# A change to a kernel

A Trainium2 kernel in Tile. Each change is traced through the code before it is run; then its result is given, and at the end why.

## The inputs

From the reference program:

~~~python
D_MODEL = 1024
BATCH = 1
SEQ = 1024
DEPTH = 1
RWKV_HEAD_DIM = 64
RWKV_DIM = D_MODEL // 2
RWKV_HEADS = RWKV_DIM // RWKV_HEAD_DIM
DECAY_LORA = 64
AAA_LORA = 64
GN_EPS = 64e-5
NSA_HEAD_DIM = 64
NSA_DIM = D_MODEL // 2
NSA_Q_HEADS = NSA_DIM // NSA_HEAD_DIM
NSA_KV_GROUPS = 2
NSA_GROUP_SIZE = NSA_Q_HEADS // NSA_KV_GROUPS
NSA_KV_DIM = NSA_KV_GROUPS * NSA_HEAD_DIM
CMP_BLOCK = 32
CMP_STRIDE = 16
CMP_HIDDEN = 256
SEL_BLOCK = 64
N_SELECT = 16
WINDOW = 512
Q_BLOCK = 128
ROPE_THETA = 500000.0
ROPE_DIM = NSA_HEAD_DIM // 4
MEM_LEN = 256
X_HEADS = 4
X_HEAD_DIM = D_MODEL // X_HEADS
D_FF = 2816
CONV_WIDTH = 3
LN_EPS = 1e-5
ALPHA = (2 * DEPTH) ** 0.25
BETA = (8 * DEPTH) ** -0.25
NEG = -1e30
BIG = 1e30
RWKV_COLS = 3 * RWKV_DIM + DECAY_LORA + AAA_LORA
NSA_COLS = NSA_DIM + 6 * NSA_KV_DIM + 3 * NSA_Q_HEADS
GATE_COLS = 2 * D_MODEL
N_IN = RWKV_COLS + NSA_COLS + GATE_COLS
kernel_name = 'hybrid_rwkv7_nsa_deepnorm_layer'
_first_inputs = setup_inputs
~~~

## The kernel

This version passes the check below. Parts that the changes do not touch are left out, as marked.

~~~python
import math
from contextlib import ExitStack
import numpy as np
import concourse.bass as bass
import concourse.tile as tile
from concourse import mybir
from concourse._compat import with_exitstack
F32 = mybir.dt.float32
F32R = mybir.dt.float32r
AF = mybir.ActivationFunctionType
OP = mybir.AluOpType
AX = mybir.AxisListType
PSUM = bass.MemoryType.PSUM
DRAM = bass.MemoryType.DRAM
P = 128
D = 1024
T = 1024
NT = T // P
HALF = 512
RC = 512
NSA0 = 3 * RC + 128
NSA_COLS = 512 + 6 * 128 + 24
GATE0 = NSA0 + NSA_COLS
FF = 2816
NF = FF // P
CH = 64
NC8 = HALF // CH
MEM = 256
ALPHA = 2.0 ** 0.25
LN_EPS = 1e-5
GN_EPS = 64e-5
DEC = math.exp(-0.5)
NEG = -1e30
X_SCALE = 256.0 ** -0.5
WUNIT = 1120
BRANCHES = (1, 2, 0)
AHEAD = 3
PB = 4
PSPLIT = "ggv"
FILL = (1, 0.9, 0.95, 0.95, 0.95, 0.95, 0.95, 0.95)
FILL0 = 0
PLAN = "mmmmmmmm" "aaaa" "a" "aaaammmm" "mmmmaaaa" "aaaa" "aa" "mmmmaama" "mmaa" "a" "maaammmm" + "aaaam" * 5
LAG = 3
GT = 8
XQ = 3
LC, LS = (2, 2)
GATES1 = (1, 1, 1, 1, 1, 1, 2, 4)
C_ONES = 0
C_GM = 128
C_M16 = 256
C_SCAN = 320
C_COS = C_SCAN + HALF
C_SIN = C_COS + P
C_CAU = C_SIN + P
C_TAIL = C_CAU + P
C_CMP = C_TAIL + P
C_CAUT = C_CMP + T
C_TAILT = C_CAUT + P
C_ANY = C_TAILT + P
C_HOT = C_ANY + 1
C_ID = C_HOT + 3
C_N = C_ID + P
def shape_constants():
# ... lines 64 to 81 left out
    half = 8
    inv = (np.float32(500000.0) ** (-np.arange(half, dtype=np.float32) * np.float32(2.0) / np.float32(16.0))).astype(np.float32)
    for tt in range(NT):
# ... lines 85 to 89 left out
    return c
def bc(ap, n):
    return ap[:, None, :].to_broadcast([ap.shape[0], n, ap.shape[1]])
class Act:
    def __init__(self, new, name, nk=8):
        self.h, self.l = [], []
        for a in range(2):
            self.h.append([new([P, 4, HALF], F32R, f"{name}h{a}{b}") for b in range(nk // 4)])
            self.l.append([new([P, 4, HALF], F32R, f"{name}l{a}{b}") for b in range(nk // 4)])
    def mov(self, k, half):
        return self.h[half][k // 4][:, k % 4, :], self.l[half][k // 4][:, k % 4, :]
    def sta(self, k, tt):
        half, q = divmod(tt, 4)
        s = slice(q * P, q * P + P)
        return self.h[half][k // 4][:, k % 4, s], self.l[half][k // 4][:, k % 4, s]
@with_exitstack
def layer_kernel(ctx: ExitStack, tc, I, out, cst):
    nc = tc.nc
    const = ctx.enter_context(tc.tile_pool(name="const", bufs=1))
    sm = ctx.enter_context(tc.tile_pool(name="sm", bufs=4))
    drp = ctx.enter_context(tc.tile_pool(name="drp", bufs=1, space=DRAM))
    cur = {}
    turn = {}
    def opened(name, side="left"):
        st = ExitStack()
        ctx.callback(st.close)
        return st, st.enter_context(tc.tile_pool(name=name, bufs=1, side=side, reuse_waits="tile"))
    def banks(name, **roles):
        if "psum" in cur:
            cur["psum"][0].close()
        st = ExitStack()
        ctx.callback(st.close)
        cur["psum"] = st, st.enter_context(tc.tile_pool(name=name, bufs=1, space=PSUM, reuse_waits="tile"))
        cur["banks"] = roles
    def stt(shape, dt=F32, name="st"):
        return cur["st"].tile(shape, dt, tag="st", name=name, bufs=cur["nst"])
    def b8(shape, dt=F32, name="b8"):
        if "plan" in cur:
            p, n = cur[next(cur["plan"])]
            return p.tile(shape, dt, tag="a8", name=name, bufs=n)
        return cur["b8"].tile(shape, dt, tag="a8", name=name, bufs=cur["n8"])
    def in_turn(key, xs):
        turn[key] = turn.get(key, -1) + 1
        return xs[turn[key] % len(xs)]
    def bank(role, name):
        b = in_turn(role, cur["banks"][role])
        return cur["psum"][1].tile([P, HALF], F32, tag=f"b{b}", name=name, bufs=1)
    def pg(name="pg"):
        return bank("g", name)
    def pss(name="pss"):
        return bank("s", name)
    def pst(name="pst"):
        return bank("t", name)
    def pso(name="pso"):
        return bank("o", name)
    V, S, G, PE, SP = nc.vector, nc.scalar, nc.gpsimd, nc.tensor, nc.sync
    ident = const.tile([P, P], F32, name="ident")
    SP.dma_start(ident, cst[:, C_ID:C_ID + P])
    _, wa = opened("wa", "right")
    x_scope, xp = opened("xp", "right")
    scope0, p0 = opened("p0")
    cur.update(st=p0, nst=6, b8=p0, n8=3, w=[wa, p0])
    banks("ps0", g=[0, 1, 2, 3], t=[4, 5, 6, 7])
    epsln = const.tile([P, 1], F32, name="epsln")
    V.memset(epsln, LN_EPS)
    epsgn = const.tile([P, 1], F32, name="epsgn")
    V.memset(epsgn, GN_EPS)
    def mm3(o, lh, ll, rh, rl, start, stop):
        PE.matmul(o, lh, rh, start=start, stop=False)
        PE.matmul(o, lh, rl, start=False, stop=False)
        PE.matmul(o, ll, rh, start=False, stop=stop)
    def split(src, h, l):
        S.activation(h, src, AF.Copy)
        V.tensor_sub(l, src, h.bitcast(F32))
    class W:
        def __init__(self, ku):
            self.ku, self.h, self.l = ku, [], []
        def at(self, k, c, m):
            u, q = divmod(k, self.ku)
            return self.h[u][:, q, c:c + m], self.l[u][:, q, c:c + m]
    def wload(pieces, kt=8):
        n = sum(p.shape[1] for p in pieces)
        w = W(min(kt, WUNIT // n))
        for k0 in range(0, kt, w.ku):
            ku = min(w.ku, kt - k0)
            wp = in_turn("w", cur["w"])
            raw = wp.tile([P, ku, n], F32, tag="raw", bufs=1, name="raw")
            h = wp.tile([P, ku, n], F32R, tag="wh", bufs=2, name="wh")
            l = wp.tile([P, ku, n], F32R, tag="wl", bufs=2, name="wl")
            o = 0
            for p in pieces:
                m = p.shape[1]
                SP.dma_start(raw[:, :, o:o + m], p[k0 * P:(k0 + ku) * P].rearrange("(k p) n -> p k n", p=P))
                o += m
            split(raw, h, l)
            w.h.append(h)
            w.l.append(l)
        return w
    def gemmT(o, w, cc, act, half, m=P, nk=8):
        for k in range(nk):
            mm3(o, *w.at(k, cc, m), *act.mov(k, half), k == 0, k == nk - 1)
    def gemmN(o, act, tt, w, cc, n, nk=8):
        for k in range(nk):
            mm3(o, *act.sta(k, tt), *w.at(k, cc, n), k == 0, k == nk - 1)
    def to_T(src, tt, act):
        half, q = divmod(tt, 4)
        for kh in range(2):
            pt = pst("toT").rearrange("p (k t) -> p k t", t=P)
            for k in range(4):
                PE.transpose(pt[:, k, :], src[:, (kh * 4 + k) * P:(kh * 4 + k + 1) * P], ident)
            sl = slice(q * P, q * P + P)
            split(pt, act.h[half][kh][:, :, sl], act.l[half][kh][:, :, sl])
    win = I["w_in"][0]
    x = I["x"][0]
    xT = Act(lambda sh, dt, n: xp.tile(sh, dt, name=n), "xT")
    xts = []
    def x_load(n):
        for _ in range(n):
            tt = len(xts)
            xt = p0.tile([P, D], F32, tag="xt", name="xt", bufs=6)
            SP.dma_start(xt, x[tt * P:(tt + 1) * P, :])
            xts.append(xt)
# ... lines 212 to 214 left out
    NV = 13 + 28 + 44 + 132 + 32
    pv = const.tile([P, NV], F32, name="pv")
# ... lines 217 to 222 left out
    for gi, grp in enumerate(groups):
        n = sum(r for _, r in grp)
        rows = p0.tile([P, P], F32, name=f"rows{gi}")
# ... lines 226 to 239 left out
        pos += n
    def pc(name, i):
        return pv[:, col[name] + i:col[name] + i + 1]
    ya = drp.tile([RC, T], F32, name="ya")
    yb = drp.tile([512, T], F32, name="yb")
    gscr = drp.tile([2048, T], F32, name="gscr")
    rawn = drp.tile([T, NSA_COLS], F32, name="rawn")
    cso = p0.tile([P, 2 * P], F32, name="cso")
    SP.dma_start(cso, cst[:, C_COS:C_CAU])
    def nsa_proj(cc, n, scale, nh, w=None, ahead=lambda tt: None):
        w = w or wload([win[:, NSA0 + cc:NSA0 + cc + n]])
        for tt in range(NT):
# ... lines 252 to 259 left out
            a = p0.tile([P, nh, 16], F32, name="rpa", tag="rpa", bufs=2)
            b = p0.tile([P, nh, 16], F32, name="rpb", tag="rpb", bufs=2)
# ... lines 262 to 267 left out
    KHc = [const.tile([P, 64], F32R, name=f"KHc{g}") for g in range(2)]
    KLc = const.tile([67, 2, 64], F32R, name="KLc")
    VC = const.tile([P, 2, 130], F32R, name="VC")
# ... lines 271 to 274 left out
    def windows(cc, pe):
        blk = b8([P, 16, 2, 63], name="blk")
        for g in range(2):
            ev = p0.tile([P, 4, 2, 64], F32, name="ev", tag="ev", bufs=2)
# ... lines 279 to 291 left out
    def compress(bh, bl, w1, w2, is_k):
        ps = pg("cm")
        for j in range(2):
            w = wload([I[w1][0][j * 1024:(j + 1) * 1024, :]])
            for k in range(8):
                mm3(ps[:126, :256], bh[:, 8 * j + k, :], bl[:, 8 * j + k, :], *w.at(k, 0, 256), j == 0 and k == 0, j == 1 and k == 7)
        hid = stt([P, 256], name="hid")
        S.activation(hid[:126], ps[:126, :256], AF.Gelu_apprx_tanh)
        w2s = sm.tile([P, 2, 64], F32, name="w2s", tag="w2s", bufs=1)
        SP.dma_start(w2s, I[w2][0].rearrange("(j p) d -> p j d", p=P))
        ps = pst("hT").rearrange("p (j i) -> p j i", i=256)
        for j in range(2):
            PE.transpose(ps[:, j, :126], hid[:126, j * P:(j + 1) * P], ident[:126, :126])
        hT = stt([P, 2, 126], name="hT")
        V.tensor_copy(hT, ps[:, :, :126])
        if is_k:
            ps = pst("kc")
            for rw in rows_h:
                for j in range(2):
# ... lines 311 to 322 left out
    kscr = drp.tile([D, MEM], F32, name="kscr")
    vscr = drp.tile([MEM, D], F32, name="vscr")
    memh = p0.tile([P, 8, MEM], F32R, name="memh")
    meml = p0.tile([P, 8, MEM], F32R, name="meml")
    def mem_T():
        for mt in range(2):
            m = p0.tile([P, D], F32, tag="xt", name="mem", bufs=6)
            SP.dma_start(m, I["mem"][0][mt * P:(mt + 1) * P, :])
            for kh in range(2):
                pt = pst("mT").rearrange("p (k t) -> p k t", t=P)
                for k in range(4):
                    PE.transpose(pt[:, k, :], m[:, (kh * 4 + k) * P:(kh * 4 + k + 1) * P], ident)
                ms = slice(mt * P, mt * P + P)
                split(pt, memh[:, kh * 4:kh * 4 + 4, ms], meml[:, kh * 4:kh * 4 + 4, ms])
    def mem_k(j):
        w = wload([I["xa_wk"][0][:, j * 256:(j + 1) * 256]])
        for q in range(2):
            ps = pg("mk")
            for k in range(8):
                mm3(ps[:, :MEM], *w.at(k, q * P, P), memh[:, k], meml[:, k], k == 0, k == 7)
            t = stt([P, MEM], name="mks")
            S.activation(t, ps[:, :MEM], AF.Copy)
            SP.dma_start(kscr[j * 256 + q * P:j * 256 + q * P + P, :], t)
    def mem_v(j):
        w = wload([I["xa_wv"][0][:, j * 256:(j + 1) * 256]])
        for mt in range(2):
            ms = slice(mt * P, mt * P + P)
            ps = pg("mv")
            for k in range(8):
                mm3(ps[:, :256], memh[:, k, ms], meml[:, k, ms], *w.at(k, 0, 256), k == 0, k == 7)
            t = stt([P, 256], name="mvs")
            S.activation(t, ps[:, :256], AF.Copy)
            SP.dma_start(vscr[ms, j * 256:(j + 1) * 256], t)
    nsa_proj(512, 256, 1.0, 2, wkv, lambda tt: to_T(xts[tt], tt, xT))
    for rows, pos, n in rowt:
        pt = pst("pv")
        PE.transpose(pt[:, :n], rows[:n, :], ident[:n, :n])
        V.tensor_copy(pv[:, pos:pos + n], pt[:, :n])
    om = const.tile([P, 17], F32, name="om")
# ... lines 362 to 365 left out
    hbias = const.tile([P, 8], F32, name="hbias")
# ... lines 367 to 385 left out
    gq = list(range(16))
    def gate_parts():
        while gq:
            j = gq.pop(0)
            w = wload([win[:, GATE0 + j * P:GATE0 + (j + 1) * P]])
            for half in range(2):
# ... lines 392 to 396 left out
                t = cur["st"].tile([P, HALF], F32, tag="gst", name="gst", bufs=1)
# ... lines 398 to 401 left out
    def gate_chunk(n=16):
        for _ in range(n):
            next(gates, None)
    scope0.close()
    r_scope, rp = opened("rp")
    cur.update(st=rp, w=[wa])
    banks("ps1", g=[0, 1], s=[2, 3, 6], b=[4], c=[5], o=[7])
    csr = rp.tile([P, C_COS], F32, name="csr")
# ... lines 410 to 412 left out
    lw = rp.tile([P, RC], F32, name="lw")
    SP.dma_start(lw[0:64, :], I["rwkv_w2"][0])
    SP.dma_start(lw[64:128, :], I["rwkv_a2"][0])
    def e2(name):
        return rp.tile([P, HALF], F32, tag="e", name=name, bufs=9)
    def ex(name):
        return rp.tile([P, HALF], F32, tag="ex", name=name, bufs=6)
    def et(name):
        return rp.tile([P, HALF], F32, tag="et", name=name, bufs=3)
    def ey(name):
        return rp.tile([P, HALF], F32, tag="ey", name=name, bufs=2)
    def ew(name):
        return rp.tile([P, HALF], F32, tag="ew", name=name, bufs=2)
    def ec(name):
        return rp.tile([P, HALF], F32, tag="ec", name=name, bufs=4)
    def k4(name, dt=F32):
        return rp.tile([P, NC8, 2, CH], dt, tag="k4", name=name, bufs=12)
    LO = rp.tile([P, T], F32, name="LO")
    def shifted(ps, dst, idx, half, last):
        S.activation(dst, ps, AF.Identity, scale=om[:, idx:idx + 1])
        V.scalar_tensor_tensor(dst[:, 1:HALF], ps[:, 0:HALF - 1], pc("rwkv_mu", idx), dst[:, 1:HALF], op0=OP.mult, op1=OP.add)
        if half == 0:
            V.tensor_copy(last, ps[:, HALF - 1:HALF])
        else:
            V.scalar_tensor_tensor(dst[:, 0:1], last, pc("rwkv_mu", idx), dst[:, 0:1], op0=OP.mult, op1=OP.add)
    def project(w, cc, idx, dsts):
        last = sm.tile([P, 1], F32, name="last", tag="last", bufs=4)
        for half in range(2):
            ps = pg("prj")
            gemmT(ps, w, cc, xT, half)
            shifted(ps, dsts[half], idx, half, last)
    def inv_norm(sq, bank_, tile_, scale, eps):
        ps = bank_("vs")
        for b in range(4):
            PE.matmul(ps[:, 2 * b:2 * b + 2], sq[:, b * P:(b + 1) * P], ones[:, 0:P:64], start=True, stop=True)
        rs = sm.tile([P, 8], F32, name="rs", tag="rs", bufs=2)
# ... lines 449 to 456 left out
        ps = bank_("bc")
# ... lines 458 to 461 left out
    def rwkv_half(hp, half, X):
        Xr, Xk, Xv = X
        AG, CU, ET, E2, E3 = (e2(n) for n in ("AG", "CU", "ET", "E2", "E3"))
        lo = LO[:, half * HALF:(half + 1) * HALF]
        cs_ = slice(hp * P, hp * P + P)
        ps = pss("pw")
        PE.matmul(ps, lw[0:64, cs_], lo[0:64], start=True, stop=True)
        S.activation(E3, ps, AF.Tanh, scale=0.5, bias=hbias[:, hp:hp + 1])
        G.tensor_scalar(E3, E3, 0.5, 0.5, op0=OP.mult, op1=OP.add)
        ps = pss("pa")
        PE.matmul(ps, lw[64:128, cs_], lo[64:128], start=True, stop=True)
        S.activation(AG, ps, AF.Tanh, scale=0.5, bias=hbias[:, 4 + hp:5 + hp])
        G.tensor_scalar(AG, AG, 0.5, 0.5, op0=OP.mult, op1=OP.add)
        r8 = lambda a: a.rearrange("p (c t) -> p c t", t=CH)
        V.tensor_tensor_scan(CU, csr[:, C_SCAN:C_SCAN + HALF], E3, 0.0, op0=OP.mult, op1=OP.add)
        S.activation(ET, CU, AF.Exp, scale=-DEC)
        S.activation(E2, CU, AF.Exp, scale=DEC)
        G.tensor_tensor(E3, CU, E3, op=OP.subtract)
        S.activation(E3, E3, AF.Exp, scale=-DEC)
        TMP, KKN = e2("TMP"), e2("KKN")
        S.activation(TMP, Xk, AF.Square, scale=pc("rwkv_k_k", hp))
        ps = inv_norm(TMP, pss, ew, 64.0, None)
        V.scalar_tensor_tensor(KKN, Xk, pc("rwkv_k_k", hp), ps, op0=OP.mult, op1=OP.mult)
        KP, BH, KH = e2("KP"), e2("BH"), e2("KH")
        S.activation(KP, AG, AF.Identity, scale=pc("rwkv_k_a", hp), bias=om[:, 13 + hp:14 + hp])
        G.tensor_tensor(KP, KP, Xk, op=OP.mult)
        V.tensor_tensor(BH, KKN, AG, op=OP.mult)
        V.tensor_tensor(BH, BH, E2, op=OP.mult)
        V.tensor_tensor(KH, KP, E2, op=OP.mult)
        WC = sm.tile([P, NC8, 1], F32, name="WC", tag="WC", bufs=3)
        G.tensor_copy(WC, r8(ET)[:, :, CH - 1:CH])
        BB, KB_ = e2("BB"), e2("KB")
        wc = r8(ET)[:, :, CH - 1:CH].to_broadcast([P, NC8, CH])
        G.tensor_tensor(r8(BB), r8(BH), wc, op=OP.mult)
        G.tensor_tensor(r8(KB_), r8(KH), wc, op=OP.mult)
        TMP, BV = e2("TMP2"), ec("BV")
        V.scalar_tensor_tensor(TMP, Xr, pc("rwkv_r_k", hp), KP, op0=OP.mult, op1=OP.mult)
        ps = pss("pbo")
        PE.matmul(ps, ones, TMP, start=True, stop=True)
        V.scalar_tensor_tensor(BV, ps, 64.0, Xv, op0=OP.mult, op1=OP.mult)
        AMR = [k4(f"AMR{h}") for h in range(2)]
# ... lines 503 to 505 left out
        GB, KS, SV, ZV = k4("GB"), k4("KS"), k4("SV"), k4("ZV")
# ... lines 507 to 525 left out
        for src, flip, dsts in ((BB, 0, (KS,)), (KB_, 1, (KS,)), (Xv, 1, (ZV, SV))):
# ... lines 527 to 529 left out
            if src is Xv:
                mv = sm.tile([P, 4, 2], F32, name="vm", tag="vm", bufs=2)
# ... lines 532 to 542 left out
        LT = GB[:, :, 0, :]
        d1 = drp.tile([8, NC8, 16, 16], F32, name="d1", tag="d1", bufs=2)
        d2 = drp.tile([2, 8, NC8, 16, 16], F32, name="d2", tag="d2", bufs=2)
# ... lines 546 to 549 left out
        LB = rp.tile([64, 16, 16], F32, name="LB", tag="LB", bufs=1)
        SP.dma_start(LB, d1.rearrange("a c s t -> (a c) s t"))
        DB = rp.tile([64, 2, 16, 16], F32, name="DB", tag="DB", bufs=1)
        G.memset(DB[:, 0], 0.0)
        G.memset(DB[:, 0].rearrange("p a b -> p (a b)")[:, 0:256:17], 1.0)
        tmp = rp.tile([64, 240], F32, name="stmp", tag="stmp", bufs=1)
# ... lines 556 to 561 left out
        UU, DD, EE = r8(et("UU")), r8(et("DD")), r8(ec("EE"))
        QQ = UU
# ... lines 564 to 572 left out
        ps = bank("b", "q1").rearrange("p (c d) -> p c d", d=CH)
# ... lines 574 to 577 left out
        ps = bank("b", "d1").rearrange("p (c d) -> p c d", d=CH)
# ... lines 579 to 585 left out
        ps = bank("b", "e1").rearrange("p (c d) -> p c d", d=CH)
# ... lines 587 to 589 left out
        V.tensor_tensor(EE, EE, ps, op=OP.add)
        ps = bank("b", "q2").rearrange("p (c d) -> p c d", d=CH)
# ... lines 592 to 598 left out
        ps = bank("b", "e2").rearrange("p (c d) -> p c d", d=CH)
# ... lines 600 to 609 left out
        for c in range(NC8):
# ... lines 611 to 613 left out
            XS = sm.tile([P, CH], F32, name="XS", tag="XS", bufs=2)
# ... lines 615 to 630 left out
        Y = ey("Y")
# ... lines 632 to 634 left out
        ps = inv_norm(Y2, pso, ew, 1.0, epsgn)
        V.tensor_tensor(Y, Y, ps, op=OP.mult)
        S.activation(Y, Y, AF.Identity, scale=pc("rwkv_gn_g", hp), bias=pc("rwkv_gn_b", hp))
        G.tensor_tensor(Y, Y, BV, op=OP.add)
        SP.dma_start(ya[hp * P:(hp + 1) * P, half * HALF:(half + 1) * HALF], Y)
    def wc_(a, n=P):
        return win[:, a:a + n]
    def piece(a):
        return wload([wc_(a)]), 0
    project(*piece(3 * RC), 12, [LO[:, 0:HALF], LO[:, HALF:T]])
    S.activation(LO[0:64, :], LO[0:64, :], AF.Tanh)
    Xs, its = {}, {}
    def pre(i):
        hp, half = divmod(i, 2)
        if half == 0:
            Xs[hp] = [[ex(f"X{a}{j}") for j in range(3)] for a in range(2)]
            for j in range(3):
                project(*piece(j * RC + hp * P), j * 4 + hp, [Xs[hp][a][j] for a in range(2)])
        its[i] = rwkv_half(hp, half, Xs[hp][half])
        next(its[i])
# ... lines 655 to 658 left out
        with tc.high_priority(offset=100000):
# ... lines 660 to 664 left out
        for _ in range(GATES1[i]):
# ... lines 666 to 668 left out
    cur.update(st=npl, nst=2, b8=npl, n8=2, w=[wa])
    banks("ps2", s=[0, 1], t=[2, 3, 4], o=[5, 6], g=[7])
    mkr = npl.tile([P, C_ANY - C_CAU], F32R, name="mkr")
    idr = npl.tile([P, P], F32R, name="idr")
    V.tensor_copy(idr, ident)
    flags = npl.tile([P, 4], F32, name="flags")
# ... lines 675 to 678 left out
    KL = npl.tile([67, 2, 2, T], F32R, name="KL")
    for br, cc in enumerate((768, 1024)):
        kl_ = b8([P, NT, P], name="kld")
        G.dma_start(kl_, rawn[:, cc:cc + P].rearrange("(a p) c -> p a c", p=P))
        KHt = npl.tile([P, 2, T], F32R, name=f"KHt{br}")
# ... lines 684 to 696 left out
        VV = npl.tile([P, NT, 2, 129], F32R, name=f"VV{br}")
# ... lines 698 to 705 left out
    def queries(qb):
        qr = stt([P, 4, 2, 64], name="qr")
        src = rawn[qb * P:(qb + 1) * P, 0:512].rearrange("t (g r d) -> g t r d", g=2, r=4)
        for g in range(2):
            SP.dma_start(qr[:, :, g, :], src[g])
        gr = sm.tile([P, 8, 3], F32, name="gr", tag="gr", bufs=3)
        SP.dma_start(gr, rawn[qb * P:(qb + 1) * P, 1280:1304].rearrange("t (h c) -> t h c", c=3))
        S.activation(gr, gr, AF.Exp, scale=-1.0)
        V.tensor_scalar(gr, gr, 1.0, None, op0=OP.add)
# ... lines 715 to 717 left out
        ps = pst("qT").rearrange("p (r t) -> p r t", t=P)
        for r in range(4):
            PE.transpose(ps[:, r, :], qr[:, r].rearrange("p g d -> p (g d)"), ident)
        Q = npl.tile([P, 8, P], F32R, tag="q", bufs=2, name="Q")
# ... lines 722 to 728 left out
    def span(qb, br):
        lo = max(0, qb - 4) if br == 2 else 0
        return lo, 1 if br == 0 else qb + 1 - lo
    nms = [npl.tile([P, 4, 67], F32R, name=f"nm{i}") for i in range(2)]
    for t_ in nms:
        V.memset(t_.bitcast(F32), 0.0)
    def maxima(qb, g, Q, Q2):
        pad = in_turn("nm", nms)
        nm = pad[:, :, 64:67]
        for br in (1, 2, 0):
# ... lines 739 to 742 left out
            if nk > HALF:
                part = sm.tile([P, 2, 4], F32, name="part", tag="part", bufs=3)
# ... lines 745 to 770 left out
        ps = pst("row")
# ... lines 772 to 775 left out
    def weights(qb, g, br, kb, Q, Q2):
        lo, nb = span(qb, br)
        kw = P if br else 64
        ks = slice((lo + kb) * P, (lo + kb + 1) * P)
        kh, kl = (KHs[br - 1][:, g, ks], KL[:, br - 1, g, ks]) if br else (KHc[g], KLc[:, g, :])
# ... lines 781 to 790 left out
        hl = npl.tile([P, 4, P], F32R, tag="ph", bufs=PB, name="ph")
        h = hl[:kw]
        l = npl.tile([P, 4, P], F32R, tag="pl", bufs=PB, name="pl") if br else hl[64:128]
        e = npl.tile([P, 4, P], F32, tag="pe", bufs=3, name="pe")[:kw]
# ... lines 795 to 801 left out
    LTURN = [G.tensor_tensor if c == "g" else V.tensor_tensor for c in PSPLIT]
    def values(qb, g, br, kb, h, l, po, gr, O):
        lo, nb = span(qb, br)
# ... lines 805 to 819 left out
        t = npl.tile([65, HALF], F32, name="po1", tag="po1", bufs=2)
# ... lines 821 to 823 left out
    def combined(qb, g, br, t, gr, O):
        ps = pst("poT")[:, 0:260].rearrange("p (r n) -> p r n", n=65)
        for r in range(4):
            PE.transpose(ps[:, r, :], t[:, r * P:(r + 1) * P], ident[0:65, 0:65])
        rs = sm.tile([P, 4], F32, name="prs", tag="prs", bufs=4)
# ... lines 829 to 832 left out
        o = d if first else npl.tile([P, 4, 64], F32, name="po2", tag="po2", bufs=2)
# ... lines 834 to 838 left out
    def stored(qb, O):
        ps = pst("oT")
        for k in range(4):
            PE.transpose(ps[:, k * P:(k + 1) * P], O[:, 2 * k:2 * k + 2, :].rearrange("p h d -> p (h d)"), ident)
        t = stt([P, 4, P], name="o1")
        S.activation(t, ps.rearrange("p (k t) -> p k t", t=P), AF.Copy)
        cur["upper"] = qb <= 4
        S.dma_start(yb[:, qb * P:(qb + 1) * P].rearrange("(k p) t -> p k t", p=P), t)
    macc = []
    def y_load(src, half, y, new):
        for k in range(4):
            t = new([P, HALF], name="yld")
            SP.dma_start(t, src[k * P:(k + 1) * P, half * HALF:(half + 1) * HALF])
            split(t, y.h[half][0][:, k], y.l[half][0][:, k])
    def y_act(yp):
        return Act(lambda sh, dt, n: yp.tile(sh, dt, tag=n, bufs=1, name=n), "y", nk=4)
    def gate_load(i, k, half, new):
        gt = new([P, HALF], name="gl")
        (S if i else SP).dma_start(gt, gscr[i * D + k * P:i * D + (k + 1) * P, half * HALF:(half + 1) * HALF])
        return gt
    def fillers():
# ... lines 860 to 863 left out
        ml = lambda sh, name: npl.tile(sh, F32, tag="ml", bufs=2, name=name)
        y = y_act(yp)
        macc.extend([yp.tile([P, 4, HALF], F32, name=f"macc{a}{b}") for b in range(2)] for a in range(2))
        for half in range(2):
# ... lines 868 to 907 left out
    def fill(n):
        owed[0] += n
        while owed[0] >= 1:
            next(more, None)
            owed[0] -= 1
    qs = {NT - 1: queries(NT - 1)}
    outs = {}
    def blocks(qb, g):
        if g == 0:
            outs[qb] = npl.tile([P, 8, 64], F32, tag="O", bufs=2, name="O")
        Q, Q2, gr = qs[qb]
        for br in BRANCHES:
            po = pso("po")
            for kb in range(span(qb, br)[1]):
                pend.append((qb, g, br, kb, *weights(qb, g, br, kb, Q, Q2), po, gr, outs[qb]))
                if len(pend) > AHEAD:
                    values(*pend.pop(0))
                yield
    pend = []
    items = [(qb, g) for qb in reversed(range(NT)) for g in range(2)]
    for _ in maxima(NT - 1, 0, *qs[NT - 1][:2]):
# ... lines 929 to 936 left out
        for z, _ in enumerate(blocks(qb, g)):
# ... lines 938 to 941 left out
        for _ in gen:
# ... lines 943 to 948 left out
    ml = lambda sh, name: npl.tile(sh, F32, tag="ph", bufs=PB, name=name)
    loaded = False
    while True:
        if not loaded and "yb" in cur:
            y_load(yb, 0, cur["yb"], ml)
            loaded = True
        if next(more, cur) is cur:
            break
    y = cur["yb"]
    todo = [(3, 6), (3, 7), (2, 4), (2, 5), (0, 0), (0, 1), (1, 2), (1, 3)]
    w = dict(zip((2, 3), cur["wmb"]))
    n_scope.close()
    _, mp = opened("mp")
    _, wb = opened("wb")
    _, sp = opened("sp")
    cur.update(st=sp, nst=9, w=[wa, wa, wb, wb], plan=iter(PLAN), m=(mp, 8))
    banks("ps3", g=[0, 1, 2], s=[3, 4, 5], t=[6, 7])
    mT = Act(b8, "mT")
    turn["w"] = 1
    for j in range(2):
        w[j] = wload([I["merge_p_b"][0][:, j * 256:(j + 1) * 256]], kt=4)
    def merged(half, k, m):
        mh, ml = mT.h[half][k // 4][:, k % 4, :], mT.l[half][k // 4][:, k % 4, :]
        S.activation(mh, m, AF.Copy, scale=0.5)
        V.scalar_tensor_tensor(ml, m, 0.5, mh.bitcast(F32), op0=OP.mult, op1=OP.subtract)
    for k in range(8):
        merged(1, k, macc[1][k // 4][:, k % 4, :])
    for j, k in todo:
        g = gate_load(1, k, 0, lambda sh, name: stt(sh, name=name))
        ps = pg("mg")
        gemmT(ps, w[j], (k % 2) * P, y, 0, nk=4)
        V.scalar_tensor_tensor(g, g, 1.0, ps, op0=OP.add, op1=OP.mult)
        G.tensor_tensor(g, g, macc[0][k // 4][:, k % 4, :], op=OP.add)
        merged(0, k, g)
    cur["ys"].close()
    _, ap_ = opened("ap")
    cur["a"] = ap_, 9
    def layer_norm(acc, gname, bname, dst):
        gb = b8([P, 2, D], name="lngb")
        SP.dma_start(gb[:, 0], I[gname][0:1].to_broadcast([P, D]))
        SP.dma_start(gb[:, 1], I[bname][0:1].to_broadcast([P, D]))
        def rows(tt):
            r = acc[tt // 2][:, tt % 2, :]
            bs = sm.tile([P, 2, 6], F32, name="bs", tag="bs", bufs=2)
            mv = sm.tile([P, 3], F32, name="mv", tag="mv", bufs=2)
            for i in range(2):
                V.bn_stats(bs[:, i, :], r[:, i * HALF:(i + 1) * HALF])
            V.bn_aggr(mv[:, 0:2], bs.rearrange("p a b -> p (a b)"))
            S.activation(mv[:, 1:2], mv[:, 1:2], AF.Sqrt, bias=epsln)
            V.reciprocal(mv[:, 1:2], mv[:, 1:2])
            V.scalar_tensor_tensor(mv[:, 2:3], mv[:, 0:1], -1.0, mv[:, 1:2], op0=OP.mult, op1=OP.mult)
            for c in [slice(0, HALF), slice(HALF, D)] if tt == NT - 1 else [slice(0, D)]:
                S.activation(r[:, c], r[:, c], AF.Identity, scale=mv[:, 1:2], bias=mv[:, 2:3])
                V.tensor_tensor(r[:, c], r[:, c], gb[:, 0, c], op=OP.mult)
                (V if tt == NT - 1 else G).tensor_tensor(r[:, c], r[:, c], gb[:, 1, c], op=OP.add)
                if dst is not None:
                    SP.dma_start(dst[tt * P:(tt + 1) * P, c], r[:, c])
            return r
        return rows
    def residual(src, order):
        acc = [b8([P, 2, D], name="acc") for _ in range(4)]
        for i in order:
            SP.dma_start(acc[i], src[i * 256:(i + 1) * 256, :].rearrange("(a p) d -> p a d", p=P))
        return acc
    def out_proj(a, wname, res, gname, bname, dst=None, order=range(NT)):
        acc = residual(res, [tt // 2 for tt in order[::2]])
        norm = layer_norm(acc, gname, bname, dst)
        nT = Act(b8, "nT")
        def add(w, j, tt):
            ps = pg("op")
            gemmN(ps[:, :256], a, tt, w, 0, 256)
            v = acc[tt // 2][:, tt % 2, j * 256:(j + 1) * 256]
            V.scalar_tensor_tensor(v, v, ALPHA, ps[:, :256], op0=OP.mult, op1=OP.add)
        cols = lambda j: wload([I[wname][0][:, j * 256:(j + 1) * 256]])
        for j in range(2):
            w = cols(j)
            for tt in order:
                add(w, j, tt)
        w = [cols(2), cols(3)]
        rows = []
        for tt in range(NT + LAG):
            if tt < NT:
                for j in range(2):
                    add(w[j], 2 + j, tt)
            if tt >= LAG:
                to_T(rows[tt - LAG], tt - LAG, nT)
            if tt < NT:
                rows.append(norm(tt))
        return nT, acc
    x1 = drp.tile([T, D], F32, name="x1")
    x1T, _ = out_proj(mT, "mix_w_o", x, "ln1_g", "ln1_b", x1, order=(4, 5, 6, 7, 0, 1, 2, 3))
    qh = [b8([P, 2, T], F32R, f"xqh{h}") for h in range(4)]
    ql = [b8([P, 2, T], F32R, f"xql{h}") for h in range(4)]
    def x_query(h):
        w = wload([I["xa_wq"][0][:, h * 256:(h + 1) * 256]])
        for half in range(2):
            for q in range(2):
                ps = pg("xq")
                gemmT(ps, w, q * P, x1T, half)
                hs = slice(half * HALF, (half + 1) * HALF)
                split(ps, qh[h][:, q, hs], ql[h][:, q, hs])
    def x_front(h, half):
        ps = []
        for q2 in range(2):
# ... lines 1053 to 1057 left out
            nm = sm.tile([P, 4], F32, name="xnm", tag="xnm", bufs=3)
# ... lines 1059 to 1067 left out
    def x_back(h, half, ps):
        PT = []
        for mt in range(2):
            pt = pst("xpt").rearrange("p (a t) -> p a t", t=P)
            for q in range(4):
                PE.transpose(pt[:, q, :], ps[q // 2][:, q % 2, mt * P:(mt + 1) * P], ident)
            PT.append([stt([P, HALF], F32R, name="xPT") for _ in range(2)])
            split(pt.rearrange("p a t -> p (a t)"), *PT[mt])
        for q in range(2):
            ps = pg("xo")
            for mt in range(2):
                ds_ = slice(h * 256 + q * P, h * 256 + q * P + P)
                mm3(ps, vm[0][:, mt, ds_], vm[1][:, mt, ds_], *PT[mt], mt == 0, mt == 1)
            k = 2 * h + q
            split(ps, oT.h[half][k // 4][:, k % 4, :], oT.l[half][k // 4][:, k % 4, :])
# ... lines 1083 to 1098 left out
    for h in range(4):
        for half in range(2):
            if half and h + XQ < 4:
                x_query(h + XQ)
            pend.append((h, half, x_front(h, half)))
            if len(pend) > 1 + (h == 3):
                x_back(*pend.pop(0))
    for a in pend:
        x_back(*a)
    x2T, acc = out_proj(oT, "xa_wo", x1, "ln2_g", "ln2_b")
    wup, wdn = I["ffn_w_up"][0], I["ffn_w_down"][0]
    def conv(ps, half, ci, last):
        c = stt([P, HALF], name="cv")
        S.activation(c, ps, AF.Identity, scale=pc("cw2", ci), bias=pc("ffn_conv_b", ci))
        for s, nme in ((1, "cw1"), (2, "cw0")):
            V.scalar_tensor_tensor(c[:, s:], ps[:, :HALF - s], pc(nme, ci), c[:, s:], op0=OP.mult, op1=OP.add)
            if half:
                V.scalar_tensor_tensor(c[:, 0:s], last[:, 2 - s:2], pc(nme, ci), c[:, 0:s], op0=OP.mult, op1=OP.add)
        if not half:
            V.tensor_copy(last, ps[:, HALF - 2:HALF])
        return c
    f = 0
    for n in (2, 4, 4, 4, 4, 4):
        done = f + n == NF
        if done:
            norm = layer_norm(acc, "ln3_g", "ln3_b", out)
        gts = []
        for i in range(n):
            w = wload([wup[:, (f + i) * P:(f + i + 1) * P], wup[:, FF + (f + i) * P:FF + (f + i + 1) * P]])
            gt = b8([P, 2, T], F32R, "gT")
            last = [sm.tile([P, 2], F32, name="cl", tag="cl", bufs=6) for _ in range(2)]
            for half in range(2):
                c = []
                for q in range(2):
                    ps = pg("up")
                    gemmT(ps, w, q * P, x2T, half)
                    c.append(conv(ps, half, q * NF + f + i, last[q]))
                S.activation(c[0], c[0], AF.Silu)
                G.tensor_tensor(c[0], c[0], c[1], op=OP.mult)
                hs = slice(half * HALF, (half + 1) * HALF)
                split(c[0], gt[:, 0, hs], gt[:, 1, hs])
            gts.append(gt)
        def add(w, j, tt):
            ps = pg("dn")
            ts_ = slice(tt * P, tt * P + P)
            for k in range(n):
                mm3(ps, gts[k][:, 0, ts_], gts[k][:, 1, ts_], *w.at(k, 0, HALF), k == 0, k == n - 1)
            v = acc[tt // 2][:, tt % 2, j * HALF:(j + 1) * HALF]
            V.scalar_tensor_tensor(v, v, 1.0 if f else ALPHA, ps, op0=OP.mult, op1=OP.add)
        cols = lambda j: wload([wdn[f * P:(f + n) * P, j * HALF:(j + 1) * HALF]], kt=n)
        if done:
            w = [cols(0), cols(1)]
            for tt in range(NT):
                for j in range(2):
                    add(w[j], j, tt)
                norm(tt)
        else:
            for j in range(2):
                w = cols(j)
                for tt in range(NT):
                    add(w, j, tt)
        f += n
_INS = ['x', 'mem', 'w_in', 'rwkv_mu', 'rwkv_w0', 'rwkv_w2', 'rwkv_a0', 'rwkv_a2', 'rwkv_k_k', 'rwkv_k_a',
        'rwkv_r_k', 'rwkv_gn_g', 'rwkv_gn_b', 'nsa_pe_k', 'nsa_pe_v', 'nsa_ck_w1', 'nsa_ck_w2', 'nsa_cv_w1',
        'nsa_cv_w2', 'merge_p_a', 'merge_p_b', 'mix_w_o', 'ln1_g', 'ln1_b', 'xa_wq', 'xa_wk', 'xa_wv', 'xa_wo',
        'ln2_g', 'ln2_b', 'ffn_w_up', 'ffn_conv_w', 'ffn_conv_b', 'ffn_w_down', 'ln3_g', 'ln3_b']
def kernel(**inputs):
    import concourse.bacc as _bacc
    from concourse.bass_utils import run_bass_kernel_spmd as _run
    nc = _bacc.Bacc("TRN2", target_bir_lowering=False, num_devices=1)
    arrays, aps = {}, {}
    for name in _INS:
        a = np.ascontiguousarray(inputs[name])
        arrays[f"in_{name}_dram"] = a
        aps[name] = nc.dram_tensor(f"in_{name}_dram", a.shape, mybir.dt.from_np(a.dtype), kind="ExternalInput").ap()
    arrays["in_const_dram"] = shape_constants()
    cst = nc.dram_tensor("in_const_dram", (P, C_N), F32, kind="ExternalInput").ap()
    out = nc.dram_tensor("out_0_dram", (1, T, D), F32, kind="ExternalOutput").ap()
# ... lines 1177 to 1181 left out
~~~

## The check

Each version is built for the chip and then run in the instruction-level simulator with its race detector on. The run must end, and the outputs must be finite and agree with the reference within bounds. A version can fail by a data race, a semaphore race, a deadlock, NaN or inf, wrong values, a read of memory that it has not written, or a refusal by the build. The simulator fills memory that was never written with NaN and refuses most reads of bytes that still belong to an earlier tile. Tile gives a tile its slot at its first write; tiles of one tag take their slots in the order in which the code first writes them, while other ready work may be reordered; a deadlock over slots is found when the kernel is built. The race detector takes semaphore waits and drains, with what follows from them, as order. Queue order serves between TensorE's matmuls and transposes, except in the row-tile case below; on another engine it does not order a compute instruction's write after an earlier compute instruction's read, whatever the distance. It also counts as data races, when nothing orders them, two engines on one PSUM bank and 32-partition quadrant, reads included; two matmuls from different row tiles of one tiling mode into one bank and quadrant; and two Pool instructions in which different Q7 cores both read or both write the same 16 partitions, the cores being counted from each operand's start partition. A wait on an engine's compute instruction covers its earlier compute instructions. Most reads of SBUF or PSUM bytes last written under another tensor's name are refused, padding included.

## Change 1, to the kernel above

~~~diff
--- before.py
+++ after.py
@@ -39,7 +39,7 @@
 PSPLIT = "ggv"
 FILL = (1, 0.9, 0.95, 0.95, 0.95, 0.95, 0.95, 0.95)
 FILL0 = 0
-PLAN = "mmmmmmmm" "aaaa" "a" "aaaammmm" "mmmmaaaa" "aaaa" "aa" "mmmmaama" "mmaa" "a" "maaammmm" + "aaaam" * 5
+PLAN = "mmmmmmmm" "aaaa" "a" "aaaammmm" "mmmmaaaa" "aaaa" "aa" "mmmmaama" "mmaa" "a" "aa" "mmmm" "ma" "mm" "aaaaaa" "mm" + "aaa" * 22 + "mma" "amm" "maaa" "aaa" "amm"
 LAG = 3
 GT = 8
 XQ = 3
@@ -297,7 +297,7 @@
                 mm3(ps[:126, :256], bh[:, 8 * j + k, :], bl[:, 8 * j + k, :], *w.at(k, 0, 256), j == 0 and k == 0, j == 1 and k == 7)
         hid = stt([P, 256], name="hid")
         S.activation(hid[:126], ps[:126, :256], AF.Gelu_apprx_tanh)
-        w2s = sm.tile([P, 2, 64], F32, name="w2s", tag="w2s", bufs=1)
+        w2s = p0.tile([P, 2, 64], F32, name="w2s", tag="w2s", bufs=1)
         SP.dma_start(w2s, I[w2][0].rearrange("(j p) d -> p j d", p=P))
         ps = pst("hT").rearrange("p (j i) -> p j i", i=256)
         for j in range(2):
@@ -959,8 +959,8 @@
     w = dict(zip((2, 3), cur["wmb"]))
     n_scope.close()
     _, mp = opened("mp")
-    _, wb = opened("wb")
-    _, sp = opened("sp")
+    wb_scope, wb = opened("wb")
+    sp_scope, sp = opened("sp")
     cur.update(st=sp, nst=9, w=[wa, wa, wb, wb], plan=iter(PLAN), m=(mp, 8))
     banks("ps3", g=[0, 1, 2], s=[3, 4, 5], t=[6, 7])
     mT = Act(b8, "mT")
@@ -981,10 +981,10 @@
         G.tensor_tensor(g, g, macc[0][k // 4][:, k % 4, :], op=OP.add)
         merged(0, k, g)
     cur["ys"].close()
-    _, ap_ = opened("ap")
+    _, ap_ = opened("ap", "right")
     cur["a"] = ap_, 9
-    def layer_norm(acc, gname, bname, dst):
-        gb = b8([P, 2, D], name="lngb")
+    def layer_norm(acc, gname, bname, dst, gb=None, last=NT - 1):
+        gb = b8([P, 2, D], name="lngb") if gb is None else gb
         SP.dma_start(gb[:, 0], I[gname][0:1].to_broadcast([P, D]))
         SP.dma_start(gb[:, 1], I[bname][0:1].to_broadcast([P, D]))
         def rows(tt):
@@ -997,10 +997,10 @@
             S.activation(mv[:, 1:2], mv[:, 1:2], AF.Sqrt, bias=epsln)
             V.reciprocal(mv[:, 1:2], mv[:, 1:2])
             V.scalar_tensor_tensor(mv[:, 2:3], mv[:, 0:1], -1.0, mv[:, 1:2], op0=OP.mult, op1=OP.mult)
-            for c in [slice(0, HALF), slice(HALF, D)] if tt == NT - 1 else [slice(0, D)]:
+            for c in [slice(0, HALF), slice(HALF, D)] if tt == last else [slice(0, D)]:
                 S.activation(r[:, c], r[:, c], AF.Identity, scale=mv[:, 1:2], bias=mv[:, 2:3])
                 V.tensor_tensor(r[:, c], r[:, c], gb[:, 0, c], op=OP.mult)
-                (V if tt == NT - 1 else G).tensor_tensor(r[:, c], r[:, c], gb[:, 1, c], op=OP.add)
+                (V if tt == last else G).tensor_tensor(r[:, c], r[:, c], gb[:, 1, c], op=OP.add)
                 if dst is not None:
                     SP.dma_start(dst[tt * P:(tt + 1) * P, c], r[:, c])
             return r
@@ -1010,10 +1010,13 @@
         for i in order:
             SP.dma_start(acc[i], src[i * 256:(i + 1) * 256, :].rearrange("(a p) d -> p a d", p=P))
         return acc
-    def out_proj(a, wname, res, gname, bname, dst=None, order=range(NT)):
+    def out_proj(a, wname, res, gname, bname, dst=None, order=range(NT), sink=None):
         acc = residual(res, [tt // 2 for tt in order[::2]])
         norm = layer_norm(acc, gname, bname, dst)
-        nT = Act(b8, "nT")
+        nT = None
+        if sink is None:
+            nT = Act(b8, "nT")
+            sink = lambda src, tt: to_T(src, tt, nT)
         def add(w, j, tt):
             ps = pg("op")
             gemmN(ps[:, :256], a, tt, w, 0, 256)
@@ -1031,7 +1034,7 @@
                 for j in range(2):
                     add(w[j], 2 + j, tt)
             if tt >= LAG:
-                to_T(rows[tt - LAG], tt - LAG, nT)
+                sink(rows[tt - LAG], tt - LAG)
             if tt < NT:
                 rows.append(norm(tt))
         return nT, acc
@@ -1105,59 +1108,206 @@
                 x_back(*pend.pop(0))
     for a in pend:
         x_back(*a)
-    x2T, acc = out_proj(oT, "xa_wo", x1, "ln2_g", "ln2_b")
     wup, wdn = I["ffn_w_up"][0], I["ffn_w_down"][0]
-    def conv(ps, half, ci, last):
-        c = stt([P, HALF], name="cv")
-        S.activation(c, ps, AF.Identity, scale=pc("cw2", ci), bias=pc("ffn_conv_b", ci))
+    x2 = drp.tile([T, D], F32, name="x2")
+    gd = drp.tile([FF, T], F32, name="gd")
+    wt = drp.tile([4, FF // 2, HALF], F32, name="wt")
+    FH = NF // 2
+    xf, BH_, BL_ = {}, {}, {}
+    def b_new(*names):
+        for n in names:
+            BH_[n] = b8([P, 4, HALF], F32R, "Bh")
+            BL_[n] = b8([P, 4, HALF], F32R, "Bl")
+    def to_B(src, tt):
+        half, q = divmod(tt, 4)
+        sl = slice(q * P, q * P + P)
+        if q == 0:
+            if half:
+                b_new("11", "21")
+                for kh in range(2):
+                    split(xf[kh, 0], BH_[f"{kh + 1}1"], BL_[f"{kh + 1}1"])
+            for kh in range(2):
+                xf[kh, half] = b8([P, 4, HALF], name="xf")
+        for kh in range(2):
+            pt = pst("toB").rearrange("p (k t) -> p k t", t=P)
+            for k in range(4):
+                PE.transpose(pt[:, k, :], src[:, (kh * 4 + k) * P:(kh * 4 + k + 1) * P], ident)
+            S.activation(xf[kh, half][:, :, sl], pt, AF.Copy)
+        if not half:
+            return
+        if q == 0:
+            b_new("22", "T1", "T3", "T2", "T4")
+        f = {n: xf[n][:, :, sl] for n in xf}
+        part = lambda n, v: split(v, BH_[n][:, :, sl], BL_[n][:, :, sl])
+        part("22", f[1, 1])
+        G.tensor_tensor(f[0, 0], f[0, 1], f[0, 0], op=OP.subtract)
+        part("T1", f[0, 0])
+        G.tensor_tensor(f[0, 1], f[1, 1], f[0, 1], op=OP.subtract)
+        part("T3", f[0, 1])
+        G.tensor_tensor(f[1, 1], f[1, 1], f[0, 0], op=OP.subtract)
+        part("T2", f[1, 1])
+        G.tensor_tensor(f[1, 0], f[1, 0], f[1, 1], op=OP.subtract)
+        part("T4", f[1, 0])
+    _, acc = out_proj(oT, "xa_wo", x1, "ln2_g", "ln2_b", x2, sink=to_B)
+    sp_scope.close()
+    wb_scope.close()
+    fp_scope, fp = opened("fp")
+    cur.update(st=fp, nst=5)
+    cur["banks"].update(u=[0, 1, 2, 3, 4, 5])
+    def up_weights(f):
+        rg, rv = (fp.tile([P, 8, P], F32, tag="r", bufs=2, name="r") for _ in range(2))
+        for r, c in ((rg, f * P), (rv, FF + f * P)):
+            SP.dma_start(r, wup[:, c:c + P].rearrange("(k p) n -> p k n", p=P))
+        hl = lambda: [fp.tile([P, 8, P], F32R, tag="w4", bufs=6, name="w4") for _ in range(2)]
+        A = [wa.tile([P, 8, P], F32R, tag=t, bufs=2, name="wA") for t in ("wh", "wl")]
+        split(rg, *A)
+        s3 = fp.tile([P, 4, P], F32, tag="s3", bufs=1, name="s3")
+        G.tensor_tensor(s3, rg[:, 0:4], rv[:, 0:4], op=OP.subtract)
+        G.tensor_tensor(rv[:, 0:4], rv[:, 0:4], rv[:, 4:8], op=OP.add)
+        G.tensor_tensor(rg[:, 0:4], rv[:, 0:4], rg[:, 0:4], op=OP.subtract)
+        G.tensor_tensor(rg[:, 4:8], rg[:, 4:8], rg[:, 0:4], op=OP.subtract)
+        g, v = hl(), hl()
+        z = wa.tile([P, 2, 4, P], F32R, tag="raw", bufs=1, name="w3")
+        split(rg, *g)
+        split(s3, z[:, 0], z[:, 1])
+        split(rv, *v)
+        lo, hi = slice(0, 4), slice(4, 8)
+        return {"11": [t[:, lo] for t in A], "12": [t[:, hi] for t in A], "S2": [t[:, lo] for t in g], "S4": [t[:, hi] for t in g],
+                "S1": [t[:, lo] for t in v], "22": [t[:, hi] for t in v], "S3": [z[:, 0], z[:, 1]]}
+    def product(ps, a, b, start=True):
+        for k in range(4):
+            mm3(ps, a[0][:, k, :], a[1][:, k, :], BH_[b][:, k, :], BL_[b][:, k, :], start and k == 0, k == 3)
+    def conv(src, c, ci):
+        S.activation(c, src, AF.Identity, scale=pc("cw2", ci), bias=pc("ffn_conv_b", ci))
         for s, nme in ((1, "cw1"), (2, "cw0")):
-            V.scalar_tensor_tensor(c[:, s:], ps[:, :HALF - s], pc(nme, ci), c[:, s:], op0=OP.mult, op1=OP.add)
-            if half:
-                V.scalar_tensor_tensor(c[:, 0:s], last[:, 2 - s:2], pc(nme, ci), c[:, 0:s], op0=OP.mult, op1=OP.add)
-        if not half:
-            V.tensor_copy(last, ps[:, HALF - 2:HALF])
-        return c
-    f = 0
-    for n in (2, 4, 4, 4, 4, 4):
-        done = f + n == NF
-        if done:
-            norm = layer_norm(acc, "ln3_g", "ln3_b", out)
-        gts = []
-        for i in range(n):
-            w = wload([wup[:, (f + i) * P:(f + i + 1) * P], wup[:, FF + (f + i) * P:FF + (f + i + 1) * P]])
-            gt = b8([P, 2, T], F32R, "gT")
-            last = [sm.tile([P, 2], F32, name="cl", tag="cl", bufs=6) for _ in range(2)]
-            for half in range(2):
-                c = []
-                for q in range(2):
-                    ps = pg("up")
-                    gemmT(ps, w, q * P, x2T, half)
-                    c.append(conv(ps, half, q * NF + f + i, last[q]))
-                S.activation(c[0], c[0], AF.Silu)
-                G.tensor_tensor(c[0], c[0], c[1], op=OP.mult)
-                hs = slice(half * HALF, (half + 1) * HALF)
-                split(c[0], gt[:, 0, hs], gt[:, 1, hs])
-            gts.append(gt)
-        def add(w, j, tt):
-            ps = pg("dn")
-            ts_ = slice(tt * P, tt * P + P)
-            for k in range(n):
-                mm3(ps, gts[k][:, 0, ts_], gts[k][:, 1, ts_], *w.at(k, 0, HALF), k == 0, k == n - 1)
-            v = acc[tt // 2][:, tt % 2, j * HALF:(j + 1) * HALF]
-            V.scalar_tensor_tensor(v, v, 1.0 if f else ALPHA, ps, op0=OP.mult, op1=OP.add)
-        cols = lambda j: wload([wdn[f * P:(f + n) * P, j * HALF:(j + 1) * HALF]], kt=n)
-        if done:
-            w = [cols(0), cols(1)]
-            for tt in range(NT):
-                for j in range(2):
-                    add(w[j], j, tt)
-                norm(tt)
-        else:
+            V.scalar_tensor_tensor(c[:, s:], src[:, :HALF - s], pc(nme, ci), c[:, s:], op0=OP.mult, op1=OP.add)
+    def edge(c, ci, last):
+        for s, nme in ((1, "cw1"), (2, "cw0")):
+            V.scalar_tensor_tensor(c[:, 0:s], last[:, 2 - s:2], pc(nme, ci), c[:, 0:s], op0=OP.mult, op1=OP.add)
+    def gated(f, half, c, d):
+        S.activation(c, c, AF.Silu)
+        G.tensor_tensor(c, c, d, op=OP.mult)
+        SP.dma_start(gd[f * P:(f + 1) * P, half * HALF:(half + 1) * HALF], c)
+    def up(f, w):
+        X = b8([P, 4, HALF], name="X")
+        Y = b8([P, 4, HALF], name="Y")
+        p1, u2, u3 = (X[:, i, :] for i in range(3))
+        cg, cv = [Y[:, i, :] for i in range(2)], [Y[:, 2 + i, :] for i in range(2)]
+        ig, iv = f, NF + f
+        last = [sm.tile([P, 2], F32, name="cl", tag="cl", bufs=6) for _ in range(2)]
+        a, b, c = (bank("u", "up") for _ in range(3))
+        product(a, w["11"], "11")
+        S.activation(p1, a, AF.Copy)
+        product(b, w["S2"], "T2")
+        V.tensor_tensor(u2, b, p1, op=OP.add)
+        product(a, w["12"], "21", False)
+        V.tensor_copy(last[0], a[:, HALF - 2:HALF])
+        conv(a, cg[0], ig)
+        product(b, w["S3"], "T3", False)
+        V.tensor_tensor(u3, b, p1, op=OP.add)
+        product(c, w["S1"], "T1")
+        V.tensor_tensor(u3, c, u3, op=OP.add)
+        conv(u3, cv[1], iv)
+        product(b, w["22"], "T4", False)
+        V.tensor_tensor(p1, b, p1, op=OP.add)
+        V.tensor_copy(last[1], p1[:, HALF - 2:HALF])
+        conv(p1, cv[0], iv)
+        gated(f, 0, cg[0], cv[0])
+        edge(cv[1], iv, last[1])
+        product(c, w["S4"], "22", False)
+        V.tensor_tensor(u2, c, u2, op=OP.add)
+        conv(u2, cg[1], ig)
+        edge(cg[1], ig, last[0])
+        gated(f, 1, cg[1], cv[1])
+    def down_sums(k):
+        q = {}
+        for i in range(2):
             for j in range(2):
-                w = cols(j)
-                for tt in range(NT):
-                    add(w, j, tt)
-        f += n
+                q[i, j] = stt([P, HALF], name="wq")
+                SP.dma_start(q[i, j], wdn[(i * FH + k) * P:(i * FH + k + 1) * P, j * HALF:(j + 1) * HALF])
+        t1, t3, t2, t4 = q[0, 0], q[0, 1], q[1, 1], q[1, 0]
+        G.tensor_tensor(t1, q[0, 1], q[0, 0], op=OP.subtract)
+        G.tensor_tensor(t3, q[1, 1], q[0, 1], op=OP.subtract)
+        G.tensor_tensor(t2, q[1, 1], t1, op=OP.subtract)
+        G.tensor_tensor(t4, q[1, 0], t2, op=OP.subtract)
+        for i, t in enumerate((t1, t2, t3, t4)):
+            SP.dma_start(wt[i, k * P:(k + 1) * P, :], t)
+    w = up_weights(0)
+    for f in range(NF):
+        now, w = w, None
+        up(f, now)
+        if f + 1 < NF:
+            w = up_weights(f + 1)
+        if f % 2 and f // 2 < FH:
+            down_sums(f // 2)
+    fp_scope.close()
+    _, fq = opened("fq")
+    gb = fq.tile([P, 2, D], F32, name="lngb")
+    cur["banks"].update(A=[0, 1, 2, 6], B=[3, 4, 5, 7])
+    def quad(i, half):
+        ts = [b8([P, 4, HALF], name="gq") for _ in range(3)]
+        for n, t in enumerate(ts):
+            ks = slice(4 * n, min(FH, 4 * n + 4))
+            m = ks.stop - ks.start
+            r0 = (i * FH + ks.start) * P
+            SP.dma_start(t[:, :m, :], gd[r0:r0 + m * P, half * HALF:(half + 1) * HALF].rearrange("(k p) t -> p k t", p=P))
+        return [ts[k // 4][:, k % 4, :] for k in range(FH)]
+    a11, a12 = quad(0, 0), quad(1, 0)
+    acc = residual(x2, range(4))
+    a21, a22 = quad(0, 1), quad(1, 1)
+    norm = layer_norm(acc, "ln3_g", "ln3_b", out, gb, last=3)
+    def temp(x, y):
+        t = fq.tile([P, HALF], F32, tag="s", bufs=2, name="s")
+        G.tensor_tensor(t, x, y, op=OP.subtract)
+        return t
+    def in_place(x, y, z, op):
+        G.tensor_tensor(x, y, z, op=op)
+        return x
+    def s2(k):
+        in_place(a21[k], a21[k], a22[k], OP.add)
+        return in_place(a11[k], a21[k], a11[k], OP.subtract)
+    wrow = lambda i, j: lambda k: wdn[(i * FH + k) * P:(i * FH + k + 1) * P, j * HALF:(j + 1) * HALF]
+    wsum = lambda i: lambda k: wt[i, k * P:(k + 1) * P, :]
+    plan = [(lambda k: a11[k], wrow(0, 0), (0, 1, 2, 3)),
+            (lambda k: a12[k], wrow(1, 0), (0,)),
+            (s2, wsum(1), (1, 2, 3)),
+            (lambda k: a21[k], wsum(0), (1, 3)),
+            (lambda k: temp(a22[k], a11[k]), wsum(2), (2, 3)),
+            (lambda k: a22[k], wsum(3), (2,)),
+            (lambda k: temp(a12[k], a11[k]), wrow(1, 1), (1,))]
+    fresh = set(range(4))
+    TAIL = 3
+    def operands(a, b, k):
+        wp = in_turn("k", [wa, wa, fq, fq, fq])
+        raw = fq.tile([P, HALF], F32, tag="wr", bufs=4, name="wr")
+        SP.dma_start(raw, b(k))
+        h = wp.tile([P, 2, HALF], F32R, tag="wh", bufs=2 if wp is wa else 3, name="kh")
+        l = wp.tile([P, 2, HALF], F32R, tag="wl", bufs=2 if wp is wa else 3, name="kl")
+        split(a(k), h[:, 0], l[:, 0])
+        split(raw, h[:, 1], l[:, 1])
+        return h, l
+    def block(ps, i, h, l, k):
+        ts = slice(i * P, i * P + P)
+        mm3(ps, h[:, 0, ts], l[:, 0, ts], h[:, 1], l[:, 1], k == 0, k == FH - 1)
+    for n, (a, b, outs) in enumerate(plan):
+        done = n == len(plan) - 1
+        ps = [bank("AB"[n % 2], "dn") for _ in range(4)]
+        hl = []
+        for k in range(FH):
+            hl.append(operands(a, b, k))
+            if not done or k < FH - TAIL:
+                for i in range(4):
+                    block(ps[i], i, *hl[k], k)
+        for i in range(4):
+            if done:
+                for k in range(FH - TAIL, FH):
+                    block(ps[i], i, *hl[k], k)
+            for o in outs:
+                tt, j = 4 * (o // 2) + i, o % 2
+                v = acc[tt // 2][:, tt % 2, j * HALF:(j + 1) * HALF]
+                V.scalar_tensor_tensor(v, v, 1.0 if n else ALPHA, ps[i], op0=OP.mult, op1=OP.add)
+            if n >= len(plan) - 2:
+                norm(4 * (n == len(plan) - 2) + i)
 _INS = ['x', 'mem', 'w_in', 'rwkv_mu', 'rwkv_w0', 'rwkv_w2', 'rwkv_a0', 'rwkv_a2', 'rwkv_k_k', 'rwkv_k_a',
         'rwkv_r_k', 'rwkv_gn_g', 'rwkv_gn_b', 'nsa_pe_k', 'nsa_pe_v', 'nsa_ck_w1', 'nsa_ck_w2', 'nsa_cv_w1',
         'nsa_cv_w2', 'merge_p_a', 'merge_p_b', 'mix_w_o', 'ln1_g', 'ln1_b', 'xa_wq', 'xa_wk', 'xa_wv', 'xa_wo',
~~~

### Trace

1. Hunks in order.
 - `PLAN`: the tail after `"mmaa" "a"` becomes `"aa" "mmmm" "ma" "mm" "aaaaaa" "mm" + "aaa" * 22 + "mma" "amm" "maaa" "aaa" "amm"`. It decides which pool (`mp`, 8 slots; `ap`, 9 slots) each `b8` call uses.
 - `w2s` moves from `sm` to `p0`.
 - `wb` and `sp` keep their scopes, to be closed later. `ap` opens on the right side.
 - `layer_norm` takes `gb` and `last`. `out_proj` takes `sink`.
 - The FFN is rewritten as a seven-product block scheme: `to_B`, `up_weights`, `up`, `down_sums`, then the `plan` loop over `quad` tiles. New DRAM tiles are `x2`, `gd`, `wt`; new pools are `fp`, `fq`; new bank roles are `u`, `A`, `B`.

2. `w2s` in `p0`. `compress` uses `hid` and `w2s` while `p0` is the stage pool, and `scope0.close()` comes after. The lines between are partly left out, but the call must precede the close because `cur["st"]` is `p0` there too. This closes as far as the printed lines go.

3. `to_B` algebra. `xf[kh, half]` holds B(kh+1, half+1). At half 1, q=0, `"11"` and `"21"` are split from `xf[kh, 0]` before any overwrite. Then, per q: f[0,0] = B12-B11 = T1, f[0,1] = B22-B12 = T3, f[1,1] = B22-T1 = T2, f[1,0] = B21-T2 = T4. Each `split` precedes the next overwrite in code order, and Tile tracks those dependencies. Every 128-column slice is written for q=0..3, so `BH_` and `BL_` are full before `up`.

4. `up_weights`. s3 = A11-A21; rv[0:4] = A21+A22 = S1; rg[0:4] = S1-A11 = S2; rg[4:8] = A12-S2 = S4. `split(rg, *A)` comes first, so `"11"` and `"12"` are the raw weights. The Pool operands are all SBUF, which the Trainium skill's PSUM page demands since GpSimd has no PSUM port. Six `w4` slots hold g and v (four tiles) per trip, and the next trip's first two fit. The others wait for the previous f's products, which are earlier in code. No cycle arises there.

5. `up`. Bank a: P1, copied to p1, then P2 added with `start` False, giving C11. Bank b: P6, u2 = P6+P1, then P7, u3 = P6+P7+P1, then P4, p1 = P1+P6+P7+P4 = C21. Bank c: P5, u3 + P5 = C22, then P3, u2 + P5 + P3 = C12. Does a resumed group without `start` lose its sum? By the skill's PSUM page, a matmul without `first_mm` adds where the bit is set; each of a, b, c owns a whole bank, so no other group's clear falls in between. By that page it adds on the chip. The halo is kept too: `last[0]` and `last[1]` take columns 510..511 of half 0 before `edge` reads them.

6. `down_sums`. Does every row of `wt` get written? It runs at f = 1, 3, ..., 21, so k = 0..10, which is 11 × 128 = 1408 = FF // 2 rows. `gd` gets rows f*128 for f = 0..21, both halves. `x2` gets all eight row tiles from `norm` through `dst`. All reads have a writer.

7. Down `plan`. At n=4, `temp(a22, a11)` is A22-S2 = A11-A21 = S3, and at n=6 `temp(a12, a11)` is A12-S2 = S4. The targets (0..3), (0), (1,2,3), (1,3), (2,3), (2), (1) match the scheme. By the algebra the values would be right if the tiles get slots.

8. Do the letters of `PLAN` line up with the `b8` calls? From the start: mT 8, acc 4, gb 1, nT 8, qh and ql 8 = 29. Then H calls in lines partly left out. Then acc 4, gb 1 for the second `out_proj`; xf 2; `b_new("11", "21")` 4; xf 2; five names 10. That makes 52 + H calls before `up`.
 The letters before `"aaa" * 22` count 8+4+1+8+8+4+2+8+4+1+2+4+2+2+6+2 = 66, so H = 14 aligns everything: the 10 letters `"mm" "aaaaaa" "mm"` fall on the five B pairs.

9. Is H bounded without the hidden lines? The old plan has 48 + 8 + 25 = 81 letters. Its printed calls are 29 + 4 + 1 + 8 + 22 gT + 1 gb = 65. The passing version never ran out, so H is at most 16.

10. How many `b8` calls does `up` make? Only `X = b8(...)` and `Y = b8(...)`: p1, u2, u3 are slices of X, and cg, cv are slices of Y. `up_weights` draws from `fp` and `wa`, `down_sums` uses `stt` from `fp`, and `conv`, `edge`, `gated` allocate nothing. So 2 × 22 = 44 calls, against 66 letters in `"aaa" * 22`. With H = 14 the loop uses letters 66..109, and the run of a's ends at 131.

11. What do the later tiles draw? `quad(0, 0)` 3, `quad(1, 0)` 3, `residual` 4, `quad(0, 1)` 3, `quad(1, 1)` 3 = 16 calls, letters 110..125. All sixteen are `a`. For H = 16 they end at 127, still before 132. The closing letters `"mma" "amm" "maaa" "aaa" "amm"`, grouped 3, 3, 4, 3, 3 exactly for these calls, are never reached: 22 are left over. `gb` comes from `fq` and does not take a letter.

12. Can nine slots serve sixteen tiles of tag `a8` in `ap`? First writes go in code order: three tiles for a11, three for a12, then `acc` tiles 7, 8, 9. The tenth, the fourth `acc` tile, needs a released slot. The earlier X and Y tiles can be finished, so all nine slots may be free at the start, but never more than nine.
 - a11: reads remain through n=6, `temp(a12[k], a11[k])`, which follows the write of a11 in `s2`.
 - a12: read at n=6 also.
 - acc tiles 0..2: updated by later products and normalised at n=5 and n=6.
 `s2` needs `a21[k]` and `a22[k]`, which are tiles 11 to 16 of the same tag. So a11 cannot be released before a21 gets a slot, and a21 cannot get one before the tenth tile does. An `acc` tile for rows 0..3 is normalised only at n=6, one for rows 4..7 at n=5; both come after the `s2` products of n=2.

13. Could some acc tile leave early by reordering? `norm` for tile 2 (rows 4, 5) runs after n=5, whose operand is `a22`, not yet loaded. No release is reachable without tiles 11 to 16. The cycle does not depend on the schedule.

14. Space, since `ap` now shares time with `fp`: mp 65536, ap 73728, wa 4480 × 5 = 22400, fp 8192 + 24576 + 2048 + 10240 = 45056, sum 206720 bytes of about 212,800. `const` and `sm` must fit in the rest, about 6,100 bytes; that total is not formed here. `fq` is 8192 + 4096 + 8192 + 24576 = 45056, equal to `fp`, so it adds no new peak. A refusal for space stays possible but unproven.

15. Weighing. The arithmetic of the block scheme, the DRAM coverage and, by the PSUM page, the accumulation on the chip all close. The plan string does not: 44 calls against 66 letters puts sixteen simultaneously needed tiles on nine `ap` slots, on every schedule and for every admissible H. The wait over slots should be found when the kernel is built. The forecast is a deadlock.

Verdict before the run: it deadlocks (chance of passing: 4 in 100).

### Result

The version deadlocked.

~~~text
DeadlockException: Deadlock detected!
Tile acc_19348 (needed by I-19352, InstDMACopy from kernel.py::1011) is waiting for a slot of tag 'a8' of pool 'ap' (bufs=9); all of that tag's slots are held by acc_19345, acc_19346, acc_19347, gq_19333, gq_19334, gq_19335, gq_19339, gq_19340, gq_19341.
Tile wr_19971 (needed by I-19972, InstDMACopy from kernel.py::1283) is waiting for a slot of tag 'wr' (without tag= or offset=, a tile's tag is its name) of pool 'fq' (bufs=4); all of that tag's slots are held by wr_19861, wr_19883, wr_19927, wr_19949.
If the tiles on a line above must be live at the same time, raise bufs= for their tag or give some of them another tag.
  line 1327, in kernel: with tile.TileContext(nc) as tc:
~~~

## Why change 1 failed

Another version passed the same check. Against the failing version (the hunks that bear on the fault; 2 others are left out):

~~~diff
--- before.py
+++ after.py
@@ -39,7 +39,7 @@
 PSPLIT = "ggv"
 FILL = (1, 0.9, 0.95, 0.95, 0.95, 0.95, 0.95, 0.95)
 FILL0 = 0
-PLAN = "mmmmmmmm" "aaaa" "a" "aaaammmm" "mmmmaaaa" "aaaa" "aa" "mmmmaama" "mmaa" "a" "aa" "mmmm" "ma" "mm" "aaaaaa" "mm" + "aaa" * 22 + "mma" "amm" "maaa" "aaa" "amm"
+PLAN = "mmmmmmmm" "aaaa" "a" "aaaammmm" "mmmmaaaa" "aaaa" "aa" "mmmmaama" "mmaa" "a" "aa" "mmmm" "ma" "mm" "aaaaaa" "mm" + "aa" * 22 + "mma" "amm" "maaa" "aaa" "amm"
 LAG = 3
 GT = 8
 XQ = 3
~~~

The rule comes from the code and the message: tag `a8` of pool `ap` has nine slots (`cur["a"] = ap_, 9`), and each `b8` call takes one letter of `PLAN`. `up` calls `b8` twice (X and Y), which is 44 letters over 22 trips, but the plan spends `"aaa" * 22`, 66 letters. The 22 surplus letters are all `a`. The sixteen calls for the final tiles therefore draw `a` every time and never reach `"mma" "amm" "maaa" "aaa" "amm"`.

`quad(0, 0)` and `quad(1, 0)` take six slots and `residual` takes three more. The fourth `acc` needs a tenth, and the message lists just those holders: six `gq` and three `acc`. None can leave. `s2` needs `a21` and `a22`, which come later on the same tag, and the `gq` and `acc` tiles stay in use past it. The `wr` line is likely a consequence: raw rows loaded for products that cannot proceed.

Hunk 1 cures it: `"aa" * 22` matches the 44 calls, so the tail gives nine `a` and seven `m`, within nine `ap` and eight `mp` slots. The rewritten `up` still makes two `b8` calls, so it does not alter this count. The change to the plan alone is not run.

On a chip. The build stops while the instructions are being ordered, so no program exists and nothing reaches a chip.

The trace in hindsight. The forecast was right. Steps 10 to 12 decided it: 44 calls against 66 letters, sixteen `a` draws, the tenth being the fourth `acc`. The message's nine holders confirm that order. Steps 8 and 9 rested on left-out lines for H, which they bounded by 16 from the old plan's 81 letters and 65 printed calls. H = 14 also agrees with the repaired plan. Step 2 rested partly on left-out lines. Step 14's space doubt is settled: the passing version keeps the same pools and builds. Step 5's resumed accumulation in `up` is not run, since the build stopped, and the passing version replaces it with a bank per product.

To carry over. When a string or iterator hands out pool slots call by call, count the allocations each loop trip makes against the letters it is given, then see which pool the tiles after the loop really draw from and how many of them must live together.
